# A change to a kernel

A Trainium2 kernel in Tile. Each change is traced through the code before it is run; then its result is given, and at the end why.

## The inputs

From the reference program:

~~~python
D_MODEL = 1024
BATCH = 1
SEQ = 512
DEPTH = 1
HEAD_DIM = D_MODEL // 16
RET_HEADS = 8
NSA_HEADS = 8
NSA_KV_GROUPS = 2
HEADS_PER_GROUP = NSA_HEADS // NSA_KV_GROUPS
RET_WIDTH = RET_HEADS * HEAD_DIM
NSA_WIDTH = NSA_HEADS * HEAD_DIM
MIX_WIDTH = RET_WIDTH + NSA_WIDTH
KV_WIDTH = NSA_KV_GROUPS * HEAD_DIM
RET_CHUNK = 128
RET_ROPE_BASE = 10000.0
NSA_ROPE_BASE = 500000.0
ROPE_DIM = HEAD_DIM // 4
CMP_BLOCK = 32
CMP_STRIDE = 16
CMP_HIDDEN = 256
SLC_BLOCK = 64
SLC_TOPK = 16
WINDOW = 512
NSA_QBLK = 64
NEG = -1e30
BIG = 1e9
EPS = 1e-6
SPLITS = (RET_WIDTH, RET_WIDTH, RET_WIDTH, RET_WIDTH, NSA_WIDTH, 6 * KV_WIDTH, 3 * NSA_HEADS, NSA_WIDTH)
PROJ_WIDTH = sum(SPLITS)
CHUNK = 64
HEAD_DIM_2 = 64
H_SB = 8
H_CH = 8
W_SB = H_SB * HEAD_DIM_2
W_CH = H_CH * HEAD_DIM_2
MIX_WIDTH_2 = W_SB + W_CH
LOOKBACK = 8
BAND = (LOOKBACK + 1) * CHUNK
REL_CLIP = 128
Q_BLOCK = 128
D_FF = 2816
PLE_DIM = 256
NEG_INF = -1e30
_drawn_inputs = setup_inputs
def setup_inputs(seed=0):
    out = dict(first_inputs(seed))
    for name, value in second_inputs(seed + 1).items():
        if name != "x":
            out[name + "_2"] = value
    return out
def setup_inputs(seed=0):
    import zlib
    import numpy as np
    out = dict(_drawn_inputs(seed))
    spreads = {}
    factors = {'g_post': 2.729,
     'cmp_pe_k': 8.0,
     'cmp_w1_k': 2.773,
     'cmp_w2_k': 2.838,
     'cmp_pe_v': 4.865,
     'rel_bias_2': 8.0,
     'g_ffn2_pre_2': 2.855,
     'g_ffn2_post_2': 4.161}
    for name, (base, spread) in spreads.items():
        noise = np.random.default_rng([zlib.crc32(name.encode()), seed]).standard_normal(out[name].shape)
        drawn = base * np.exp(spread * noise) if base else spread * noise
        out[name] = __import__('jax').numpy.asarray(drawn.astype(out[name].dtype))
    for name, factor in factors.items():
        out[name] = (out[name] * factor).astype(out[name].dtype)
    return out
~~~

## The kernel

This version passes the check below. Parts that the changes do not touch are left out, as marked.

~~~python
import heapq
import math
from collections import deque
from contextlib import ExitStack
import numpy as np
import concourse.bass as bass
import concourse.tile as tile
from concourse import mybir
from concourse.bass_utils import run_bass_kernel_spmd as _run
F32 = mybir.dt.float32
F32R = mybir.dt.float32r
I32 = mybir.dt.int32
# ... lines 13 to 16 left out
P = 128
SEQ = 512
D = 1024
NT = SEQ // P
HD = 64
D_FF = 2816
NF = D_FF // P
NC_CMP = 31
# ... lines 25 to 40 stand in the diff
    if a.shape[1] < 1024:
        a = np.concatenate([a, np.zeros((P, 1024 - a.shape[1]), np.float32)], axis=1)
    return a
def _nsa_perm():
    return np.concatenate([np.arange(h * HD, (h + 1) * HD) for p in range(4) for h in (p, p + 4)])
def weight_items():
    items = []
    def tm(name, src, cols, nks, rows=None):
        k0 = 0
        for i, nk in enumerate(nks):
# ... lines 51 to 55 left out
            items.append(((name, i), f))
            k0 += nk
    r = np.arange
    two = [2] * 4
# ... lines 60 to 62 left out
    for j in range(4):
        tm(("mod", j), "w_ada", np.concatenate([r(D + j * 256, D + j * 256 + 256), r(j * 256, j * 256 + 256)]), two)
    for i in range(4):
        for nm, cols in (("rqk0", np.concatenate([r(0, 256), r(512, 768)])), ("kv", r(2560, 2816))):
            def f(inp, i=i, cols=cols):
                return _tm(inp["w_in"][0], cols, 2 * i, 2)
            items.append(((nm, i), f))
    tm("rv", "w_in", r(1024, 1536), two)
    tm("rqk1", "w_in", np.concatenate([r(256, 512), r(768, 1024)]), two)
    tm("gl", "w_in", r(3328, 3352), [8])
    for which in ("k", "v"):
        for i in range(4):
# ... lines 75 to 77 left out
            items.append((("w1" + which, i), f))
    def f2(inp):
        a = np.stack([inp["cmp_w2_" + s][0].reshape(2, P, HD) for s in "kv"])
        a = a.transpose(2, 0, 1, 3).reshape(P, 256)
        return np.concatenate([a, np.zeros((P, 768), np.float32)], axis=1)
    items.append((("w2", 0), f2))
    for h in range(2):
        c0 = 2 * D + h * 512
        tm(("ada", 2, h), "w_ada", r(c0, c0 + 512), two)
    tm("nq", "w_in", 2048 + perm, two)
    tm("kvsw", "w_in", r(2560 + 256, 2560 + 768), two)
# ... lines 89 to 93 left out
    for h in range(2):
        tm(("wo", h), "w_out", r(h * 512, h * 512 + 512), two, rows=out_rows)
# ... lines 96 to 102 left out
    def pair(nm, c0, i):
        tm((nm, i), "w_in_2", r(c0 + i * P, c0 + (i + 1) * P), [8])
# ... lines 105 to 107 left out
    tm("va", "w_in_2", r(1024, 1536), two)
# ... lines 109 to 114 left out
    tm("vb", "w_in_2", r(2560, 3072), two)
# ... lines 116 to 118 left out
    for h in range(2):
        tm(("wo2", h), "w_out_2", r(h * 512, h * 512 + 512), two)
    ffn(2)
    for h in range(2):
        tm(("pg", h), "w_ple_gate_2", r(h * 512, h * 512 + 512), two)
    return items
ITEMS = weight_items()
ITEM_NAMES = [n for n, _ in ITEMS]
SIDE = ("w1k", "w1v", "w2")
ITEM_WHOLE = [n[0][0] in ("mod", "ada") for n in ITEM_NAMES]
ITEM_STREAM = [1 if n[0] in SIDE or w else 0 for n, w in zip(ITEM_NAMES, ITEM_WHOLE)]
WIDTH = {"kv": 512, "gl": 192, "w2": 256}
ITEM_WIDTH = [WIDTH.get(n[0], 1024) for n in ITEM_NAMES]
# ... lines 132 to 138 stand in the diff
    z = np.zeros((P, 64), f)
    z[:, 0:32] = np.power(f(10000.0), -(np.arange(32, dtype=f) / f(32)))[None]
    z[:, 32:40] = np.power(f(500000.0), -(np.arange(8, dtype=f) / f(8)))[None]
    z[:, 40] = (i >= 31)
    a = np.zeros((P, 1024), f)
    a[:, 0:128] = (i[:, None] <= i[None, :])
    a[:, 128 + 384:640] = np.where(i[None, :] <= i[:, None], 0.0, BIG)
# ... lines 146 to 148 left out
    gq = np.exp(t[:, None] * lg[None, :]) * HD ** -0.5
    gk = np.exp(-t[:, None] * lg[None, :])
    dec = np.stack([np.concatenate([gq[:, g * 4:g * 4 + 4], gk[:, g * 4:g * 4 + 4]], axis=1) for g in range(2)], axis=1)
    a[:, 768:832] = dec.reshape(NT, P, 16).transpose(1, 0, 2).reshape(P, 64)
# ... lines 153 to 164 stand in the diff
    host = {k: np.asarray(v) for k, v in inp.items()}
    out = {"wpack": np.stack([fn(host) for _, fn in ITEMS])}
    out["x"] = f("x")[0]
# ... lines 168 to 170 left out
    kp = np.zeros(P, np.int32)
    kp[:64] = np.concatenate([pos[n], pos[n]])
    out["pos"] = np.ascontiguousarray(np.concatenate([pos.reshape(NT, P).T, kp[:, None]], axis=1))
# ... lines 174 to 184 left out
    rb = f("rel_bias_2")[0]
# ... lines 186 to 188 left out
    out["rb"] = np.ascontiguousarray(rb[:, idx].transpose(1, 0, 2))
    out["rbf"] = np.ascontiguousarray(np.broadcast_to(rb[:, 256][None, :], (P, 8)))
    out["pt"] = np.ascontiguousarray(f("p_2")[0, 0].T.reshape(2, P, SEQ).transpose(1, 0, 2))
    out["k0"], out["k1"], out["k2"], out["ident"] = const_tables()
    return out
WINDOW, WARM, COLD = 3413.0, 0.7, 0.39
class Order:
# ... lines 196 to 202 left out
    def __init__(self, prog):
        self.tc, self.slots, self.follow = prog.tc, prog.slots, prog.follow
        block = max(prog.nc.python_module().functions[0].blocks, key=lambda b: len(b.instructions))
        self.ins = [i for i in block.instructions if not i.opcode.startswith("Tile")]
# ... lines 207 to 211 left out
        self.before = self.depend()
# ... lines 213 to 221 left out
        return int(np.prod([n for _, n in list(ap.ap)[1:]]))
    def space(self, ap):
        return self.slots.get(ap.tensor.name, ("D", 0))[0][0]
    def ns(self, i, e):
        src, dst = self.views(i.ins), self.views(i.outs)
# ... lines 227 to 231 left out
        if e == "PE":
            return (n if src[0].dtype != F32 else 4 * n if n > P else 256) / 2.4
        wide = [x for x in src if self.free_size(x) > 1]
        m = max([n] + [self.free_size(x) for x in wide])
        ptr = len(src) - len(wide)
        sbuf = all(self.space(x) == "s" for x in src + dst)
        if e == "Activation":
            return 51 + 42 * (self.space(src[0]) == "s") + m / 1.2 + 93 * (len(src) + len(dst) - 2)
        if e == "Pool":
            if m == 1:
# ... lines 242 to 248 stand in the diff
    def box(self, ap):
        name, off, dims = ap.tensor.name, ap.offset, [list(x) for x in ap.ap]
        if name not in self.slots:
# ... lines 252 to 256 left out
    def depend(self):
        before = [set() for _ in self.ins]
        turn = [set() for _ in self.ins]
        held, seen, users, was, first = {}, {}, {}, {}, {}
        for i, ins in enumerate(self.ins):
            acc = [(self.box(x), w) for w, xs in enumerate((ins.ins, ins.outs)) for x in self.views(xs)]
            for (slot, t, p0, p1, f0, f1), w in acc:
                if held.get(slot) != t:
                    was[t], held[slot], seen[t], users[t] = held.get(slot), t, [], []
# ... lines 266 to 282 left out
        runs = []
        for i, ins in enumerate(self.ins):
            if self.eng[i] != "Activation":
                continue
            s = self.SETS.get(str(ins.func).split(".")[-1]) if self.views(ins.outs) else "load"
# ... lines 288 to 306 left out
    def schedule(self, before, behind, prio, hop, gated=False):
        slow, window, use, carry = gated, 0, 0.0, 0.0
# ... lines 309 to 311 left out
        free = dict.fromkeys(engines, 0)
# ... lines 313 to 354 left out
        when = {}
# ... lines 356 to 371 left out
        self.items = [i for i, w in enumerate(ITEM_STREAM) if w == which]
# ... lines 373 to 376 left out
        self.raw, self.hl = {}, {}
# ... lines 378 to 380 left out
        self.margin, self.when = plan
# ... lines 382 to 405 left out
    def free(self, name):
        k = self.live.pop(name)
        self.until[k] = self.when.get(name, (0, 0))[1]
        self.idle.append(k)
# ... lines 410 to 418 left out
class Prog:
# ... lines 420 to 442 left out
    def U(self, shape, dt=F32, s="u"):
        return self.take(self.au, shape, dt, s)
    def S(self, shape, dt=F32, s="s"):
        return self.take(self.as_, shape, dt, s)
    def B(self, s="b"):
        return self.take(self.ab, [P, 512], F32, s)
    def free(self, *tiles):
        for t in tiles:
            if isinstance(t, (list, tuple)):
                self.free(*t)
            else:
                arena, name = self.own.pop(t.tensor.name)
                arena.free(name)
    def fifo(self, shape, dt, name, tag, bufs):
        t = self.sb.tile(shape, dt, name=name, tag=tag, bufs=bufs)
        k = self.turn[tag] = self.turn.get(tag, -1) + 1
# ... lines 459 to 462 left out
    def C(self, shape, dt=F32, s="c"):
        n = self.name(s)
        return self.fifo(shape, dt, n, "sc_" + n, 1)
    def wtile(self, st, kind, dt, u=False):
        if st.which or u:
            return self.U([P, 1024], dt, kind)
        n = {"raw": st.n_raw, "wh": st.n_hl, "wl": st.n_hl}[kind]
        return self.fifo([P, 1024], dt, self.name(kind), "sw_" + kind, n)
    def dma_item(self, st):
        i = st.items[st.dma_at]
        w = ITEM_WIDTH[i]
        u = not st.which and len(st.raw) - len(st.raw_u) >= st.n_raw
        if u:
            st.raw_u.add(st.dma_at)
        t = self.wtile(st, "raw", F32, u)
        self.loads[i] = self.nc.sync.dma_start(t[:, :w], self.a["wpack"][i][:, :w]).ins.name
        st.raw[st.dma_at] = t
        st.dma_at += 1
    def pump(self, st, lim_dma=None, lim_split=None):
        n = len(st.items)
        if self.hold is not None and not st.which:
            lim_split = self.hold
        while True:
            ready = st.split_at < n and st.split_at in st.raw and (lim_split is None or st.split_at < lim_split)
            if ready and st.held + len(st.hl) - len(st.early) < st.n_hl:
                self.split_item(st)
            elif ready and len(st.early) < self.early and len(self.au.idle) >= self.reserve + 2:
                st.early.add(st.split_at)
# ... lines 491 to 495 left out
    def room(self, st):
        if len(st.raw) - len(st.raw_u) < st.n_raw:
            return True
        return not st.which and len(st.raw_u) < self.early_raw and len(self.au.idle) >= self.reserve + 1
    def split_item(self, st):
        w = ITEM_WIDTH[st.items[st.split_at]]
        raw = st.raw.pop(st.split_at)
        if ITEM_WHOLE[st.items[st.split_at]]:
            st.hl[st.split_at] = (raw,)
# ... lines 505 to 510 stand in the diff
        nm = nm[0] if isinstance(nm, tuple) else nm
        pool = not self.auto or (u and POOL_EARLY) or nm in POOL_SPLIT
        eng = self.nc.gpsimd if pool else self.nc.vector
        eng.tensor_tensor(l[:, :w], raw[:, :w], h[:, :w].bitcast(F32), op=ALU.subtract)
        if st.which or st.split_at in st.raw_u:
            st.raw_u.discard(st.split_at)
            self.free(raw)
        st.hl[st.split_at] = (h, l)
        st.split_at += 1
    def get(self, name):
        st = self.streams[ITEM_STREAM[ITEM_AT[name]]]
        i = st.at
        assert ITEM_NAMES[st.items[i]] == name, (ITEM_NAMES[st.items[i]], name)
        if i not in st.hl:
            assert st.held + len(st.hl) - len(st.early) < st.n_hl
            if i not in st.raw:
                self.dma_item(st)
            self.split_item(st)
        st.at += 1
        st.held += 1
        return st.hl.pop(i)
    def put(self, name, it, **kw):
        i = ITEM_AT[name]
        st = self.streams[ITEM_STREAM[i]]
        st.held -= 1
        i = st.items.index(i)
        if st.which or i in st.early:
# ... lines 538 to 541 left out
    def mm3(self, out, ah, al, bh, bl, start, stop):
        mm = self.nc.tensor.matmul
        mm(out, ah, bh, start=start, stop=False)
        mm(out, ah, bl, start=False, stop=False)
        mm(out, al, bh, start=False, stop=stop)
    def mm3f(self, out, ah, al, bh, bl, start, stop):
        mm = self.nc.tensor.matmul
        mm(out, ah, bh, start=start, stop=False)
        mm(out, al, bh, start=False, stop=False)
        mm(out, ah, bl, start=False, stop=stop)
    def tm_group(self, name, nks, lhs, banks, ncols=512, blk=2, tail=None, done=None, used=None):
# ... lines 553 to 557 left out
        for lo, hi in zip(cuts[:-1], cuts[1:]):
            if lo == hi:
                continue
            its = {i: self.get((name, i)) for i in range(lo, hi)}
            for t in range(len(banks)):
                for i in range(lo, hi):
                    h, l = its[i]
                    for kk in range(nks[i]):
                        k = int(ks[i]) + kk
                        ah, al = lhs(k, t)
                        c = slice(kk * ncols, (kk + 1) * ncols)
                        self.mm3(banks[t][:, :ncols], ah, al, h[:, c], l[:, c], k == 0, k == last)
# ... lines 570 to 577 left out
    def fm_part(self, it, xh, xl, bank, ks, c0=0, c1=512):
# ... lines 579 to 599 left out
        it = self.get((name, 0))
        yield from self.fm_part(it, xh, xl, bank, range(8))
        self.put((name, 0), it)
    def tr4(self, src, dh, dl, t, n=4, keep=False):
# ... lines 604 to 614 left out
    def stack_q(self, q, src, scale=1.0):
# ... lines 616 to 626 left out
        nc.vector.tensor_tensor(kl, src, k[0].bitcast(F32), op=ALU.subtract)
# ... lines 628 to 633 left out
    def two(self, s):
# ... lines 635 to 637 left out
        src = self.a[s]
# ... lines 639 to 653 left out
        b.xh = b.xl = None
# ... lines 655 to 663 left out
        nc.scalar.activation(junk, src, AF.Square, scale=1.0 / 32, accum_out=b.ss[:, t, h:h + 1])
# ... lines 665 to 688 left out
        src = b.x[t] if b.gnext is None else b.fg[t]
# ... lines 690 to 767 left out
class Part1(Prog):
    def k1s(self, key, w):
        return self.k1[:, C1[key]:C1[key] + w]
# ... lines 771 to 807 left out
        for src, dst, w0, n, c in ((cos, self.cosd, 0, 4, 32), (sin, self.sind, 0, 4, 32),
                                   (cos, self.cos16, 128, 5, 8), (sin, self.sin16, 128, 5, 8)):
# ... lines 810 to 871 left out
        self.ident = self.C([P, P], F32, "ident")
# ... lines 873 to 888 left out
        self.eps5, self.eps6 = self.C([P, 1], F32, "eps5"), self.C([P, 1], F32, "eps6")
        nc.gpsimd.memset(self.eps5, 1e-5)
        nc.gpsimd.memset(self.eps6, EPS)
        self.ones = self.C([P, P], F32, "ones")
# ... lines 893 to 897 left out
        self.xh, self.xl = [], []
# ... lines 899 to 1009 left out
    def rot_group(self, g, banks):
# ... lines 1011 to 1013 left out
        for t in range(NT):
# ... lines 1015 to 1018 left out
            for j in range(4):
                nc.tensor.transpose(b[:, j * P:(j + 1) * P], Af[:, j * P:(j + 1) * P], self.ident)
            self.free(A)
            c = slice(t * P, (t + 1) * P)
# ... lines 1023 to 1028 left out
    def rot16(self, qs, n, t, rows=P):
        nc = self.nc
        ab = self.S([P, 2, n, 16], F32, "nab")
# ... lines 1032 to 1034 left out
        nc.vector.tensor_tensor(A, qs[:, :, 0:16], cs[:, None, :].to_broadcast([rows, n, 16]), op=ALU.mult)
        for a in range(2):
            nc.vector.tensor_tensor(Bt[:, :, a * 8:(a + 1) * 8], qs[:, :, (1 - a) * 8:(2 - a) * 8],
                                    sn[:, a, :][:, None, :].to_broadcast([rows, n, 8]), op=ALU.mult)
        nc.vector.tensor_tensor(qs[:, :, 0:16], A, Bt, op=ALU.add)
        self.free(ab)
    def kv_out(self, bk):
        nc = self.nc
        self.K2 = self.U([P, 2, 2, 256], F32, "K2")
        for kv in range(2):
            for g in range(2):
                for par in range(2):
                    src = bk[kv][g * 64:(g + 1) * 64, :].rearrange("p (m two) -> p m two", two=2)[:, :, par]
                    dst = self.K2[par * 64:(par + 1) * 64, kv, g, :]
                    if kv == 0:
                        nc.scalar.activation(dst, src, AF.Copy)
# ... lines 1051 to 1054 left out
    def proj_rv(self):
# ... lines 1056 to 1058 left out
        def done(t):
# ... lines 1060 to 1063 left out
            vs = self.S([P, 8, 64], F32, "vs")
            nc.vector.tensor_tensor(vs, v3, m[:, :, None].to_broadcast([P, 8, 64]), op=ALU.subtract)
            self.free(banks[t])
            for g in range(2):
                d, s = self.rv[g][t // 2][:, t % 2], vs[:, g * 4:g * 4 + 4]
                nc.scalar.activation(d[:, :, 0:64], s, AF.Copy)
                nc.vector.tensor_tensor(d[:, :, 64:128], s, d[:, :, 0:64].bitcast(F32), op=ALU.subtract)
# ... lines 1071 to 1073 left out
        banks = self.rqk1 = Banks(self, "rqk1")
        yield from self.tm_group("rqk1", [2] * 4, self.lhs_x, banks)
    def proj_gl(self):
# ... lines 1077 to 1096 stand in the diff
        nc = self.nc
        self.nq = [self.two("nq") for _ in range(2)]
        banks = Banks(self, "nq")
        qs = {}
        def done(t):
            qs[t] = self.S([P, 8, 64], F32, "nqs")
            nc.scalar.activation(qs[t], banks[t].rearrange("p (h c) -> p h c", h=8), AF.Copy, scale=-HD ** -0.5)
# ... lines 1104 to 1106 left out
        for t in range(NT):
            b = self.B("tp")
            for j in range(4):
                nc.tensor.transpose(b[:, j * P:(j + 1) * P], qs[t].rearrange("p h c -> p (h c)")[:, j * P:(j + 1) * P],
                                    self.ident)
# ... lines 1112 to 1117 left out
    def proj_kvsw(self):
# ... lines 1119 to 1122 left out
        def done(t):
# ... lines 1124 to 1126 left out
            ks = kss[t] = self.S([P, 4, 64], F32, "ks")
            nc.scalar.activation(ks.rearrange("p (s g) c -> p s (g c)", s=2), v[:, :, 0, :], AF.Copy)
            vv = v[:, :, 1, :].rearrange("p s (g c) -> p s g c", g=2)
            vh = self.vsw[t // 2][:, t % 2, :, :, 0:64]
            nc.scalar.activation(vh, vv, AF.Copy)
            nc.vector.tensor_tensor(self.vsw[t // 2][:, t % 2, :, :, 64:128], vv, vh.bitcast(F32), op=ALU.subtract)
# ... lines 1133 to 1136 left out
        for t in range(NT):
            b = self.B("tp")
            for j in range(2):
                nc.tensor.transpose(b[:, j * P:(j + 1) * P], kss[t].rearrange("p h c -> p (h c)")[:, j * P:(j + 1) * P],
                                    self.ident)
# ... lines 1142 to 1147 left out
    def windows(self, kv):
# ... lines 1149 to 1151 left out
        for g in range(2):
            src = self.K2[:, kv, g, :]
            win = bass.AP(tensor=src.tensor, offset=src.offset, ap=[list(src.ap[0]), [1, 16], [8, NC_CMP]])
            nc.vector.tensor_tensor(Ff[:, :, g, 0:NC_CMP], win, self.pe[:, kv, :, None].to_broadcast([P, 16, NC_CMP]), op=ALU.add)
        fs = [self.U([P, 8, 2, 64], F32R, "Fhl") for _ in range(2)]
        for u in range(2):
            v = Ff[:, u * 8:(u + 1) * 8].rearrange("p m g n -> p m (g n)")
            nc.scalar.activation(fs[u][:, :, 0, :], v, AF.Copy)
            nc.vector.tensor_tensor(fs[u][:, :, 1, :], v, fs[u][:, :, 0, :].bitcast(F32), op=ALU.subtract)
        self.free(Ff)
        return fs
    def compress(self):
# ... lines 1164 to 1167 left out
        for kv, nm in enumerate("kv"):
# ... lines 1169 to 1202 left out
            hh, hl = hb[:, 0], hb[:, 1]
# ... lines 1204 to 1210 left out
        wh, wl = it = self.get(("w2", 0))
        outs = []
        for kv in range(2):
            b = self.B("w2")
            hh, hl = hid[kv][:, 0], hid[kv][:, 1]
            M = 64 if kv == 0 else 128
            for j in range(2):
                c = slice(kv * 128 + j * 64, kv * 128 + (j + 1) * 64)
                sel = (lambda z: z[:, j].rearrange("p r n -> p (r n)")[:, 0:M])
# ... lines 1220 to 1230 left out
        for g in range(2):
# ... lines 1232 to 1234 left out
            for x in (r, o):
                nc.scalar.activation(d[x, 0, :], tp[0:64, c], AF.Copy)
            nc.vector.tensor_tensor(d[r, 1, :], tp[0:64, c], d[0:64, 0, :].bitcast(F32), op=ALU.subtract)
        self.vcr = self.C([P, 128], F32R, "vcr")
        nc.scalar.activation(self.vcr[:, 0:64], outs[1][:, 0:64], AF.Copy)
        nc.vector.tensor_tensor(self.vcr[:, 64:128], outs[1][:, 0:64], self.vcr[:, 0:64].bitcast(F32), op=ALU.subtract)
        self.free(tp, outs)
        yield
    def gate_row(self):
        nc = self.nc
        self.gpost = self.row("g_post")
        for h in range(2):
# ... lines 1247 to 1249 left out
            nc.tensor.matmul(b, self.ones, m, start=True, stop=True)
            self.free(m)
            c = slice(h * 512, (h + 1) * 512)
# ... lines 1253 to 1261 left out
    def new_pt(self):
        return self.U([P, 1024], F32R, "pth"), self.U([P, 1024], F32R, "ptl"), self.S([P, 2, 256], F32R, "ptz")
    def pt_split(self, pt, piece, src, eng=None):
        nc = self.nc
        H, L, Z = pt
        h, l = {"X": (H[:, 0:512], L[:, 0:512]), "Y": (H[:, 512:1024], L[:, 512:1024]), "Z": (Z[:, 0, :], Z[:, 1, :])}[piece]
        nc.scalar.activation(h, src, AF.Copy)
        (eng or nc.vector).tensor_tensor(l, src, h.bitcast(F32), op=ALU.subtract)
# ... lines 1270 to 1277 left out
    def fixup(self, bank, o, half):
        nc = self.nc
        r, q = slice(half * 64, half * 64 + 64), slice(64 - half * 64, 128 - half * 64)
        tmp = self.S([P, 512], F32, "fx")
        nc.scalar.activation(tmp[r, :], bank[q, :], AF.Copy)
        nc.vector.tensor_tensor(o[r, :], bank[r, :], tmp[r, :], op=ALU.add)
        self.free(tmp, bank)
    def qk_t(self, bank, c0, jb, q, k, kl, rows, first=True):
        qc = slice(jb * P, 512)
        kc = slice(jb * P, (jb + 1) * P)
        o = bank[:, c0:c0 + 512 - jb * P]
        mm = self.nc.tensor.matmul
        skip = not first
        mm(o, k[:, kc], q[:, qc], start=first, stop=False, skip_group_check=skip)
        mm(o, kl[rows, kc], q[rows, qc], start=False, stop=True, skip_group_check=skip)
    def square(self, r, o, first, pool=False):
        nc = self.nc
        sq = r if first else self.S([P, 512], F32, "sq")
# ... lines 1296 to 1299 left out
        if not first:
            (nc.gpsimd if pool else nc.vector).tensor_tensor(r, r, sq, op=ALU.add)
            self.free(sq)
# ... lines 1303 to 1309 stand in the diff
        nc.scalar.activation(w, r, AF.Square)
        nc.vector.scalar_tensor_tensor(w, b, count * eps, w, op0=ALU.add, op1=ALU.mult)
        self.free(b)
        nc.gpsimd.tensor_scalar(w, w, -0.5 / count, 1.5, op0=ALU.mult, op1=ALU.add)
        return w
# ... lines 1315 to 1321 stand in the diff
        o_ret = self.o_ret[g]
        def scores(h, piece):
            p, r = h // 2, slice(64 * (h % 2), 64 * (h % 2) + 64)
            qk = rq[h % 2][:, p], rq[2 + h % 2][:, p], rq[4][:, p]
            b = self.B("rs")
            if piece == "Y":
# ... lines 1328 to 1330 left out
                nc.vector.tensor_tensor(d, d, rmask[:, None, :].to_broadcast([P, 2, P]), op=ALU.mult)
                self.pt_split(pts[h], "Y", b)
            else:
                jb = 0 if piece == "X" else 2
                self.qk_t(b, 0, jb, *qk, r)
                nc.vector.tensor_tensor(b[:, 0:P], b[:, 0:P], rmask, op=ALU.mult)
                self.pt_split(pts[h], piece, b[:, 0:512 - jb * P])
# ... lines 1338 to 1340 left out
            self.av(b, pts.pop(h), lambda jb: self.rv[g][jb // 2][:, jb % 2, h, :], True, True)
            self.fixup(b, o_ret[:, h // 2], h % 2)
# ... lines 1343 to 1349 stand in the diff
        for h in range(5):
            if h < 4:
# ... lines 1352 to 1359 left out
            if h < 4:
                scores(h, "Y")
# ... lines 1362 to 1368 left out
    def sm_scores(self, st, it, q, k, kl, rows, add):
        nc = self.nc
        n = (it + 1) * P
        c = slice(it * P, (it + 1) * P)
# ... lines 1373 to 1377 left out
        nc.vector.tensor_tensor_reduce(pr, b[:, :n], add(it), 1.0, BIG, op0=ALU.add, op1=ALU.min, accum_out=m[:, it, 0:1])
        self.free(b)
        nc.scalar.activation(pr, pr, AF.Exp, bias=m[:, it, 0:1], scale=-1.0, accum_out=m[:, it, 2:3])
# ... lines 1381 to 1386 left out
    def sm_trans(self, st, piece):
# ... lines 1388 to 1391 left out
        if piece == "X":
            bl = [(0, it) for it in range(4)]
        elif piece == "Y":
# ... lines 1395 to 1397 left out
        for n, (jb, it) in enumerate(bl):
            nc.tensor.transpose(b[:, n * P:(n + 1) * P], st["p"][it][:, jb * P:(jb + 1) * P], self.ident)
        self.pt_split(st["pt"], piece, b[:, 0:len(bl) * P])
        self.free(b)
    def sm_pipeline(self, units):
        prev = None
        for u in chain(units, [None]):
            if u is not None:
                u["m"] = self.T([P, NT, 4], "sm")
                u["pr"] = [self.S([P, 512], F32, "pr") for _ in range(3)]
# ... lines 1408 to 1431 left out
        nc.scalar.activation(e, glf, AF.Exp, scale=-1.0)
# ... lines 1433 to 1522 left out
        self.xh, self.xl = self.mh, self.ml
# ... lines 1524 to 1585 left out
    def used_x(self):
        xh, xl = self.xh, self.xl
        def used(k):
            if k % 2:
                self.free(xh[k // 2], xl[k // 2])
        return used
class Part2(Part1):
    def ffn(self, n, gnext):
        nc = self.nc
        ah, al = [], []
        def act(i, bg, bu):
# ... lines 1597 to 1599 left out
            s = self.S([P, 512], F32, "silu")
# ... lines 1601 to 1604 left out
            nc.scalar.activation(h, s, AF.Copy)
            nc.vector.tensor_tensor(l, s, h.bitcast(F32), op=ALU.subtract)
# ... lines 1607 to 1612 left out
        for i in range(first, NF):
            b = []
            for nm in "gu":
                b.append(self.B("gu"))
                run_all(self.fm_tile((f"{nm}{n}", i), self.xh, self.xl, b[-1]))
            act(i, *b)
        self.free(self.xh, self.xl)
        grow = self.row(f"g_ffn{n}_post_2")
        nc.gpsimd.tensor_scalar(grow, grow, 0.5, 1.0, op0=ALU.mult, op1=ALU.mult)
        def lhs(k, t):
            c = slice(t * P, (t + 1) * P)
            return ah[k // 2][:, k % 2, c], al[k // 2][:, k % 2, c]
        def used(k):
            if k % 2:
                self.free(ah[k // 2], al[k // 2])
# ... lines 1628 to 1638 stand in the diff
        else:
            self.stack_k([x[:, i] for x in tiles[2:4]], tiles[4][:, i], b)
            self.double_k([x[:, i] for x in tiles[2:4]])
        self.free(b)
    def qk2(self, nm, scale, half, halves=False):
        tiles = self.qk[nm, half] = [self.U([P, 2, 512], F32R, "qk") for _ in range(5)]
        names = [(z, z + nm, half * 2 + i, i) for i in range(2) for z in "qk"]
        if halves:
            _, bs = self.first_halves([((w, j), 0) for _, w, j, _ in names], nm)
            for b, (z, _, _, i) in zip(bs.values(), names):
                self.qk_out(tiles, z, i, b, scale)
                self.ready.add((nm, half * 2 + i))
        else:
            for z, w, j, i in names:
                b = self.B(nm)
                yield from self.fm_tile((w, j), self.xh, self.xl, b)
                self.qk_out(tiles, z, i, b, scale)
                if z == "k":
                    self.ready.add((nm, half * 2 + i))
    def v2(self, nm):
# ... lines 1659 to 1661 left out
        def done(t):
            v3 = banks[t].rearrange("p (h c) -> p h c", h=8)
            for hh in range(2):
                d = vt[hh][t // 2][:, t % 2]
                s = v3[:, hh * 4:hh * 4 + 4]
                nc.scalar.activation(d[:, :, 0:64], s, AF.Copy)
                nc.vector.tensor_tensor(d[:, :, 64:128], s, d[:, :, 0:64].bitcast(F32), op=ALU.subtract)
            self.free(banks[t])
        yield from self.tm_group(nm, [2] * 4, self.lhs_x, banks, done=done)
    def head(self, nm, h):
# ... lines 1672 to 1674 left out
        p, r = (h // 2) % 2, slice(64 * (h % 2), 64 * (h % 2) + 64)
        return (t[h % 2][:, p], t[2 + h % 2][:, p], t[4][:, p]), r
    def vop(self, nm, h):
        return lambda jb: self.v[nm][h // 4][jb // 2][:, jb % 2, h % 4, :]
# ... lines 1679 to 1687 stand in the diff
            s["T"], s["TZ"] = self.U([P, 1024], F32, "st"), self.S([P, 256], F32, "stz")
            s["t"] = {"X": s["T"][:, 0:512], "Y": s["T"][:, 512:1024], "Z": s["TZ"]}
            H, L, Z = s["sp"] = self.new_pt()
            s["sph"] = {"X": H[:, 0:512], "Y": H[:, 512:1024], "Z": Z[:, 0, :]}
            s["spl"] = {"X": L[:, 0:512], "Y": L[:, 512:1024], "Z": Z[:, 1, :]}
            for piece in "YZX":
                b = s["b"][piece] = self.B("z")
# ... lines 1695 to 1701 stand in the diff
                nc.scalar.activation(t, t, AF.Exp)
                nc.scalar.activation(t, t, AF.Ln, bias=1.0)
                yield
            for piece in "YZX":
# ... lines 1706 to 1714 stand in the diff
        def acc(h):
            s = st[h]
            for piece in "YZX":
                b = s["b"][piece]
                for jb in ((3, 1) if piece == "Y" else ((2,) if piece == "Z" else (0,))):
                    c0 = pos[jb][1]
                    for j2 in range(jb, 4):
                        pc, s0 = pos[j2]
                        n = 512 - P * j2
                        w = tri if j2 == jb else ones
                        o = b[:, c0 + (j2 - jb) * P:c0 + 512 - jb * P]
                        for src in (s["sph"], s["spl"]):
                            mm(o, w, src[pc][:, s0:s0 + n], start=False, stop=True, skip_group_check=True)
# ... lines 1728 to 1733 stand in the diff
                self.pt_split(s["sp"], piece, s["t"][piece], nc.gpsimd if ST_A else nc.vector)
            self.free(s["T"], s["TZ"])
        def out(h):
# ... lines 1737 to 1742 left out
        for h in todo + [None]:
# ... lines 1744 to 1749 left out
            while gs:
                for g in list(gs):
                    try:
                        next(g)
                        yield
                    except StopIteration:
# ... lines 1756 to 1762 stand in the diff
            def begin():
                bt = bias["t"] = self.S([P, 512], F32, "bias")
                nc.gpsimd.memset(bt[:, 0:256], 0.0)
                nc.vector.tensor_scalar(bt[:, 256:512], self.rb[h // 4][:, h % 4, :], self.rbf[:, h:h + 1], -1.0,
                                        op0=ALU.subtract, op1=ALU.mult)
                nc.gpsimd.tensor_tensor(bt[:, 384:512], bt[:, 384:512], bm, op=ALU.add)
# ... lines 1769 to 1776 left out
            return dict(qk=qk, rows=rows, add=lambda it: bias["t"][:, 512 - (it + 1) * P:512], gate=None, begin=begin,
                        finish=finish)
        yield from self.sm_pipeline(unit(h) for h in heads)
    def norm2(self, r):
        w = self.feature_rstd(r, self.ones, 512, EPS, self.eps6)
        self.nc.vector.tensor_tensor(r, r, w, op=ALU.mult)
        self.free(w)
    def mixed2(self, o, r, gc, xh, xl):
        nc = self.nc
        for i in range(4):
            t = o[i // 2][:, i % 2]
            nc.vector.scalar_tensor_tensor(t, t, gc[:, i:i + 1], r, op0=ALU.mult, op1=ALU.mult)
            h, l = xh[i // 2][:, i % 2], xl[i // 2][:, i % 2]
            nc.scalar.activation(h, t, AF.Copy)
            nc.vector.tensor_tensor(l, t, h.bitcast(F32), op=ALU.subtract)
        self.free(o)
    def ple(self):
        nc = self.nc
        pp = [self.U([P, 1024], F32, "pp") for _ in range(NT)]
        for t in range(NT):
# ... lines 1797 to 1801 left out
        def half(t, h, bank):
            s = self.S([P, 512], F32, "sg")
            c = slice(h * 512, (h + 1) * 512)
# ... lines 1805 to 1816 left out
    def part2(self):
# ... lines 1818 to 1825 left out
        run_all(self.qk2("a", HD ** -0.5, 0, halves=True))
# ... lines 1827 to 1832 left out
        f = self.fill = self.qk2("a", HD ** -0.5, 1)
# ... lines 1834 to 1839 left out
        f = chain(self.qk2("b", -HD ** -0.5, 0), vb())
# ... lines 1841 to 1845 left out
        gc = self.C([P, 8], F32, "gc")
        nc.sync.dma_start(gc, self.a["gout"])
        self.rbf = self.C([P, 8], F32, "rbf")
        nc.sync.dma_start(self.rbf, self.a["rbf"])
        self.rb = [self.U([P, 4, 256], F32, "rb") for _ in range(2)]
        for i in range(2):
            nc.sync.dma_start(self.rb[i], self.a["rb"][:, i * 4:(i + 1) * 4, :])
        self.o_b = [self.U([P, 2, 512], F32, "ob") for _ in range(2)]
        def fill():
# ... lines 1855 to 1858 left out
            yield from self.qk2("b", -HD ** -0.5, 1)
            self.free(self.xh, self.xl)
            self.xh, self.xl = self.new_x()
            self.mixed2(self.o_a, sq[:, 0], gc[:, 0:4], self.xh[0:2], self.xl[0:2])
            self.wo2 = self.out_begin("wo2", 4, self.lhs_of(self.xh, self.xl))
# ... lines 1864 to 1866 left out
        f = self.fill = fill()
        self.weave(self.band(range(0, 8)), f, W_BAND)
# ... lines 1869 to 1879 stand in the diff
        self.ffn(2, None)
# ... lines 1881 to 1887 stand in the diff
    pass
def program(nc, tc, a, out, stop=None, dump=None, plan=None, rehearse=False):
# ... lines 1890 to 1901 left out
def tensors(nc, arrays):
    a = {n: nc.dram_tensor(f"in_{n}_dram", v.shape, mybir.dt.from_np(v.dtype), kind="ExternalInput").ap()
         for n, v in arrays.items()}
    return a, nc.dram_tensor("out_0_dram", (SEQ, D), F32, kind="ExternalOutput").ap()
def rehearse(new, arrays, margins=MARGINS):
    when = {}
# ... lines 1908 to 1916 left out
def kernel(**inputs):
# ... lines 1918 to 1926 left out
    r = _run(nc, [{f"in_{n}_dram": v for n, v in arrays.items()}], core_ids=[0])
    return r.results[0]["out_0_dram"].reshape(1, SEQ, D)
~~~

## The check

Each version is built for the chip and then run in the instruction-level simulator with its race detector on. The run must end, and the outputs must be finite and agree with the reference within bounds. A version can fail by a data race, a semaphore race, a deadlock, NaN or inf, wrong values, a read of memory that it has not written, or a refusal by the build. The simulator fills memory that was never written with NaN and refuses most reads of bytes that still belong to an earlier tile. Tile gives a tile its slot at its first write; tiles of one tag take their slots in the order in which the code first writes them, while other ready work may be reordered; a deadlock over slots is found when the kernel is built. The race detector takes semaphore waits and drains, with what follows from them, as order. Queue order serves between TensorE's matmuls and transposes, except in the row-tile case below; on another engine it does not order a compute instruction's write after an earlier compute instruction's read, whatever the distance. It also counts as data races, when nothing orders them, two engines on one PSUM bank and 32-partition quadrant, reads included; two matmuls from different row tiles of one tiling mode into one bank and quadrant; and two Pool instructions in which different Q7 cores both read or both write the same 16 partitions, the cores being counted from each operand's start partition. A wait on an engine's compute instruction covers its earlier compute instructions. Most reads of SBUF or PSUM bytes last written under another tensor's name are refused, padding included.

## Change 1, to the kernel above

~~~diff
--- before.py
+++ after.py
@@ -25,16 +25,17 @@
 NEG = -1e30
 BIG = 1e30
 EPS = 1e-6
-N_UNITS, N_SMALL = 34, 11
+N_UNITS, N_SMALL = 33, 12
 W_ROT, W_RET0, W_RET1, W_CMP, W_NSA, W_ST0, W_ST1, W_BAND = 2.0, 3.0, 2.4, 1.0, 0.4, 1.0, 2.0, 0.6
 LAG, EARLY, EARLY_RAW, NEXT = 2, 4, 3, 6
 BEFORE, RESERVE = 0, 8
 POOL_EARLY = 1
 POOL_SPLIT = {}
 ST_H, ST_L, ST_A, RB = 0, 0, 0, 0
-PP_BEFORE = 2
+PP_BEFORE = 4
 PP_AT = 0
-MARGINS = [2000] * 3
+VAR = 1
+MARGINS = [3000] * 5
 def _tm(w, cols, k0, nk):
     a = w[k0 * P:(k0 + nk) * P, cols]
     a = a.reshape(nk, P, a.shape[1]).transpose(1, 0, 2).reshape(P, -1)
@@ -132,7 +133,6 @@
 ITEM_AT = {n: i for i, n in enumerate(ITEM_NAMES)}
 C0 = dict(inv_r=0, inv_n=32, vis=40)
 C1 = dict(rmask=0, cm=128, ones64=640, dec=768, cmask=832)
-C2 = dict(sneg=0, tri=128, ones=256, bmask=384, onesf=512)
 def const_tables():
     f = np.float32
     i = np.arange(P)
@@ -153,12 +153,9 @@
     n = np.arange(32)
     ok = (16 * n[None, :] + 31 <= t[:, None]) & (n[None, :] < NC_CMP)
     a[:, 832:960] = np.where(ok, 0.0, BIG).reshape(NT, P, 32).transpose(1, 0, 2).reshape(P, 128)
-    b = np.zeros((P, 640), f)
-    b[:, 0:128] = np.where(i[:, None] < i[None, :], 0.0, NEG)
+    b = np.zeros((P, 256), f)
+    b[:, 0:128] = np.where((i[:, None] // 64 >= i[None, :] // 64), 0.0, BIG)
     b[:, 128:256] = np.where(i[:, None] >= i[None, :], -1.0, 0.0)
-    b[:, 256:384] = -1.0
-    b[:, 384:512] = np.where((i[:, None] // 64 >= i[None, :] // 64), 0.0, BIG)
-    b[:, 512:640] = 1.0
     return z, a, b, np.eye(P, dtype=f)
 def layout(inp):
     f = lambda s: np.asarray(inp[s])
@@ -242,7 +239,13 @@
                 return 464 if i.opcode == "TensorTensor" else 98 + 83 * (len(src) or -1)
             if i.opcode == "TensorCopy":
                 return 119 + 3.34 * m
-            return 147 + 2.1 * m if i.opcode == "TensorTensor" else 98 + m / 1.2 + 83 * (ptr + 1 - (not wide))
+            if i.opcode == "TensorScalarPtr" and len(src) == 1:
+                return 161 + m / 1.2
+            if "AffineSelect" in i.opcode:
+                return 128 + m / 1.1
+            if i.opcode == "Memset":
+                return 36 + m / 1.2
+            return 147 + 2.1 * m if i.opcode == "TensorTensor" else 78 + m / 1.2 + 83 * (ptr + 1 - (not wide))
         if i.opcode == "Reciprocal":
             return 68 + 6.26 * m
         return 68 + 61 * ptr + m / 0.96 / (2 if sbuf and len(wide) == 1 and i.opcode != "TensorReduce" else 1)
@@ -505,6 +508,14 @@
             st.split_at += 1
             return
         u = st.split_at in st.early
+        if ITEM_NAMES[st.items[st.split_at]][0] == "gl":
+            t = self.wtile(st, "wh", F32R, u)
+            v, r = t[:, :2 * w].rearrange("p (k z c) -> p k z c", k=8, z=2), raw[:, :w].rearrange("p (k c) -> p k c", k=8)
+            self.nc.scalar.activation(v[:, :, 0, :], r, AF.Copy)
+            self.nc.vector.tensor_tensor(v[:, :, 1, :], r, v[:, :, 0, :].bitcast(F32), op=ALU.subtract)
+            st.hl[st.split_at] = (t,)
+            st.split_at += 1
+            return
         h, l = self.wtile(st, "wh", F32R, u), self.wtile(st, "wl", F32R, u)
         self.nc.scalar.activation(h[:, :w], raw[:, :w], AF.Copy)
         nm = ITEM_NAMES[st.items[st.split_at]][0]
@@ -1077,20 +1088,23 @@
         self.gl = self.C([P, NT, 24], F32, "gl")
         nc = self.nc
         b = self.B("gl")
-        h, l = it = self.get(("gl", 0))
+        w, = it = self.get(("gl", 0))
         for k in range(8):
-            c = slice(k * 24, (k + 1) * 24)
-            self.mm3(b[0:24, :], h[:, c], l[:, c], self.xh[k // 2][:, k % 2, :], self.xl[k // 2][:, k % 2, :], k == 0, k == 7)
+            c = slice(k * 48, (k + 1) * 48)
+            nc.tensor.matmul(b[0:48, :], w[:, c], self.xh[k // 2][:, k % 2, :], start=k == 0, stop=False)
+            nc.tensor.matmul(b[0:48, :], w[:, c], self.xl[k // 2][:, k % 2, :], start=False, stop=k == 7)
             yield
         self.put(("gl", 0), it)
         g = self.S([P, 512], F32, "gl")
-        nc.scalar.activation(g[0:24, :], b[0:24, :], AF.Copy)
+        nc.scalar.activation(g[0:48, :], b[0:48, :], AF.Copy)
         self.free(b)
         b = self.B("gl")
         for t in range(NT):
-            nc.tensor.transpose(b[:, t * 24:(t + 1) * 24], g[0:24, t * P:(t + 1) * P], self.ident[0:24, 0:24])
+            nc.tensor.transpose(b[:, t * 48:(t + 1) * 48], g[0:48, t * P:(t + 1) * P], self.ident[0:48, 0:48])
         self.free(g)
-        nc.vector.tensor_copy(self.gl.rearrange("p t c -> p (t c)"), b[:, 0:NT * 24])
+        v = b[:, 0:NT * 48].rearrange("p (t z c) -> p t z c", t=NT, z=2)
+        nc.vector.tensor_copy(self.gl, v[:, :, 0, :])
+        nc.vector.tensor_tensor(self.gl, self.gl, v[:, :, 1, :], op=ALU.add)
         self.free(b)
         yield
     def proj_nq(self):
@@ -1303,7 +1317,15 @@
     def feature_rstd(self, r, sel, count, eps, epsc):
         nc = self.nc
         b = self.B("var")
-        nc.tensor.matmul(b, sel, r, start=True, stop=True)
+        if sel.dtype == F32R:
+            h, l = self.S([P, 512], F32R, "vh"), self.S([P, 512], F32R, "vl")
+            nc.scalar.activation(h, r, AF.Copy)
+            nc.gpsimd.tensor_tensor(l, r, h.bitcast(F32), op=ALU.subtract)
+            nc.tensor.matmul(b, sel, h, start=True, stop=False)
+            nc.tensor.matmul(b, sel, l, start=False, stop=True)
+            self.free(h, l)
+        else:
+            nc.tensor.matmul(b, sel, r, start=True, stop=True)
         nc.scalar.activation(r, b, AF.Ln, scale=1.0 / count, bias=epsc)
         nc.scalar.activation(r, r, AF.Exp, scale=-0.5)
         w = self.S([P, 512], F32, "newton")
@@ -1315,7 +1337,9 @@
     def retention(self, g):
         nc = self.nc
         rmask = self.k1s("rmask", 128)
-        ones64 = self.k1s("ones64", 128)
+        if not g:
+            self.ones64 = self.C([P, P], F32R, "ones64")
+            nc.scalar.activation(self.ones64, self.k1s("ones64", 128), AF.Copy)
         self.o_ret.append(self.U([P, 2, 512], F32, "oret"))
         pts = {}
         rq = self.rq[g]
@@ -1343,7 +1367,7 @@
         def norm(p):
             r = self.S([P, 512], F32, "sq")
             self.square(r, o_ret[:, p], True)
-            w = self.feature_rstd(r, ones64, HD, 1e-5, self.eps5)
+            w = self.feature_rstd(r, self.ones64 if VAR else self.k1s('ones64', 128), HD, 1e-5, self.eps5)
             nc.gpsimd.tensor_tensor(o_ret[:, p], o_ret[:, p], r, op=ALU.mult)
             nc.vector.tensor_tensor(o_ret[:, p], o_ret[:, p], w, op=ALU.mult)
             self.free(r, w)
@@ -1628,11 +1652,11 @@
         self.out_end(self.out_begin(f"d{n}", NF // 2, lhs), grow, lambda t: self.xs[t], gnext and self.row(gnext), used)
     def load_k2(self):
         nc = self.nc
-        self.k2 = self.U([P, 640], F32, "k2")
+        self.k2 = self.C([P, 256], F32, "k2")
         nc.sync.dma_start(self.k2, self.a["k2"])
-        self.k2r = self.U([P, 512], F32R, "k2r")
-        nc.scalar.activation(self.k2r[:, 0:384], self.k2[:, 0:384], AF.Copy)
-        nc.scalar.activation(self.k2r[:, 384:512], self.ident, AF.Copy)
+        self.k2r = self.C([P, 256], F32R, "k2r")
+        nc.scalar.activation(self.k2r[:, 0:128], self.k2[:, 128:256], AF.Copy)
+        nc.scalar.activation(self.k2r[:, 128:256], self.ones, AF.Copy, scale=-1.0)
     def qk_out(self, tiles, z, i, b, scale):
         if z == "q":
             self.stack_q([x[:, i] for x in tiles[0:2]], b, scale)
@@ -1679,9 +1703,13 @@
     def stick(self, heads):
         nc = self.nc
         mm = nc.tensor.matmul
-        sneg, tri, ones, idr = (self.k2r[:, i * P:(i + 1) * P] for i in range(4))
+        tri, ones = self.k2r[:, 0:128], self.k2r[:, 128:256]
         pos = {0: ("X", 0), 1: ("Y", 0), 2: ("Z", 0), 3: ("Y", 384)}
         st = {}
+        def mask(t, piece):
+            two = piece == "Y"
+            d = t.rearrange("p (a c) -> p a c", a=4)[:, 0:4:3, :] if two else t[:, 0:P]
+            nc.gpsimd.affine_select(d, d, [[0, 2], [1, P]] if two else [[1, P]], ALU.is_ge, 0.0, base=-1, channel_multiplier=-1)
         def zs(h):
             qk, r = self.head("a", h)
             s = st[h] = {"b": {}}
@@ -1695,7 +1723,6 @@
                 for jb in ((1, 3) if piece == "Y" else ((2,) if piece == "Z" else (0,))):
                     c0 = pos[jb][1]
                     self.qk_t(b, c0, jb, *qk, r, first=c0 == 0)
-                    mm(b[:, c0:c0 + P], idr, sneg, start=False, stop=True, skip_group_check=True)
                 w = 256 if piece == "Z" else 512
                 t = s["t"][piece]
                 nc.vector.tensor_scalar(t, b[:, :w], 80.0, None, op0=ALU.min)
@@ -1706,9 +1733,10 @@
                 w = 256 if piece == "Z" else 512
                 t, b = s["t"][piece], s["b"][piece]
                 nc.vector.tensor_tensor(t, b[:, :w], t, op=ALU.max)
+                mask(t, piece)
                 h_, l_ = s["sph"][piece], s["spl"][piece]
                 if ST_H:
-                    nc.gpsimd.tensor_scalar(h_, t, 1.0, None, op0=ALU.mult)
+                    nc.gpsimd.tensor_scalar(h_, t, 1.0, 1.0, op0=ALU.mult, op1=ALU.mult)
                 else:
                     nc.vector.tensor_copy(h_, t)
                 (nc.gpsimd if ST_L else nc.vector).tensor_tensor(l_, t, h_.bitcast(F32), op=ALU.subtract)
@@ -1728,6 +1756,7 @@
                 w = 256 if piece == "Z" else 512
                 t = s["t"][piece]
                 nc.scalar.activation(t, b[:, :w], AF.Exp)
+                mask(t, piece)
                 self.free(b)
                 yield
             for piece in "XYZ":
@@ -1756,7 +1785,7 @@
                         gs.remove(g)
     def band(self, heads):
         nc = self.nc
-        bm = self.k2[:, 384:512]
+        bm = self.k2[:, 0:128]
         def unit(h):
             qk, rows = self.head("b", h)
             bias = {}
@@ -1869,11 +1898,10 @@
         run_all(f)
         release("b", 0)
         release("b", 1)
-        self.free(self.rb, self.k2r)
+        self.free(self.rb)
         self.norm2(sq[:, 1])
         self.mixed2(self.o_b, sq[:, 1], gc[:, 4:8], self.xh[2:4], self.xl[2:4])
         self.free(sq)
-        self.free(self.k2)
         if self.stop == "mixed2":
             return
         self.out_end(self.wo2, self.row("g_mix_post_2"), lambda t: self.xs[t], self.row("g_ffn2_pre_2"), self.used_x())
@@ -1881,7 +1909,7 @@
         self.ple()
         assert all(st.at == len(st.items) for st in self.streams)
 def DOUBLE(nc):
-    return lambda o, x: nc.gpsimd.tensor_scalar(o, x.bitcast(F32), 1.0, None, op0=ALU.mult)
+    return lambda o, x: nc.gpsimd.tensor_scalar(o, x.bitcast(F32), 1.0, 1.0, op0=ALU.mult, op1=ALU.mult)
 def SCALE_ENGINE(nc):
     return nc.gpsimd
 class Rehearsed(Exception):
~~~

### Trace

**Step 1. Hunks in order.**
- Constants: units 34→33, small slots 11→12, `PP_BEFORE`, `VAR`, `MARGINS` of five.
- `C2` dropped. `k2` shrinks to [128,256]: band mask in 0:128, triangle of -1 in 128:256.
- `ns`: new cost estimates for Pool.
- `split_item`: a branch for "gl", one `wh` tile with hi and lo interleaved.
- `proj_gl`: 48 output rows, two matmuls per k, a sum at the end.
- `feature_rstd`: F32R split with two new small tiles, `vh` and `vl`.
- `retention`: `ones64` as an F32R constant.
- `load_k2`: `k2` and `k2r` move from units to constants.
- `stick`: the mask matmul goes; Pool `affine_select` on SBUF instead.
- `band`: mask from `self.k2[:, 0:128]`. Frees of `k2`, `k2r` removed.
- `DOUBLE`: second multiply by 1.0.

**Step 2. k2 layout.** `load_k2` loads 256 columns from an array of 256. `k2r[:, 0:128]` copies `k2[:, 128:256]`, which holds -1 where i >= j, as the old `tri` did. `k2r[:, 128:256]` is `self.ones` times -1.0, the old -1 block, provided `self.ones` is all ones. Its memset is left out, but `norm2` sums over features with it and `gate_row` multiplies by it. `bm = self.k2[:, 0:128]` holds the block mask formerly at 384:512. The old onesf columns have no printed reader.

**Step 3. Lifetime of k2 and k2r.** Both come from `self.C`, whose tag is unique with `bufs` 1, and which registers nothing printed for `free`. Both free calls are removed with the move; keeping them would have failed at `self.own.pop`. No slot is shared.

**Step 4. The gl split.** w = 192. `t[:, :384]` views as k=8, z=2, c=24; `raw[:, :192]` views as k=8, c=24. ScalarE writes z=0, VectorE writes z=1 from raw minus hi. All 384 columns are written. In `proj_gl`, k=0 reads 0:48, k=3 reads 144:192, k=7 reads 336:384, each 24 hi then 24 lo columns. Nothing unwritten is read.

**Step 5. The gl accumulation.** The first matmul has `start=k == 0`, the last `stop=k == 7`. Output rows 0:48 touch quadrants 0 and 1 in both matmuls, so the start clears both and the rest add. Rows 0:24 get hi·(xh+xl), rows 24:48 lo·(xh+xl). The sum is the old result plus the tiny lo·xl term.

**Step 6. The gl transposes.** Each takes [48,128] with a 48×48 identity into columns t*48; the last ends at 192. `v` views 192 as t=4, z=2, c=24. The copy reads z=0, the add reads z=1 with `self.gl` from SBUF. That is one PSUM tensor input, which the Trainium skill's PSUM page allows; two would read the second as zeros. The copy-to-add dependency on VectorE is an ordinary tracked one.

**Step 7. Does the early return in `split_item` skip bookkeeping?** Yes: the branch returns before `st.raw_u.discard(...)` and `self.free(raw)`. The gl item is in stream 0, so this matters only if its raw tile came from the unit arena, meaning `len(st.raw) - len(st.raw_u) >= st.n_raw` when it was loaded. Then one unit would stay owned, and `room` would count one tile too many as unit-held. One consequence is a lost 4 KiB unit out of 33, not stale data: an owned slot is never reused. Part 2 meanwhile gives back two units by moving `k2` and `k2r`, against one removed. `n_raw`, the occupancy then and the arena's failure path are left out, so exhaustion does not follow from the printed lines. It stays a risk.

**Step 8. Skipped wl tile.** `fifo` keeps its turn per tag, so `sw_wl` merely gets one tile fewer. `held` counts items and still bounds wh tiles by `n_hl`. The one-element tuple passes through `get` intact; the freeing lines of `put` are left out.

**Step 9. `feature_rstd`.** `h` is written by ScalarE, `l` by Pool from SBUF `r` and `h`; no PSUM operand reaches Pool. Two matmuls, start then stop, fill the bank. `r` is overwritten by `Ln` only after `h` and `l` have read it, a write-after-read that Tile tracks. Both are freed before `newton` is taken, so the peak is two smalls beside `r` against one before; `N_SMALL` rises by one. `norm2` passes F32 `self.ones` and takes the old branch.

**Step 10. `ones64`.** It is made when `retention(0)` starts, by an F32R-writing activation. `retention(1)` reads `self.ones64`; the weave lines are left out, but `self.o_ret.append` followed by `self.o_ret[g]` already requires group 0 to begin first.

**Step 11. The stick mask geometry.** The select keeps where -1 - p + j >= 0, so j > p; the old `sneg` was 0 where i < j. Same set. Piece X: jb 0, diagonal 0:128. Z: jb 2, 0:128. Y: `a=4`, `0:4:3` picks blocks 0 and 3, columns 0:128 (jb 1) and 384:512 (jb 3). The pattern has step 0 over the two blocks and 1 over columns, matching [128,2,128].

**Step 12. Mask values.** Old masked softplus was max(-1e30, ln(1+0)) = 0; the new fill is 0.0. After the second Exp the old value was exp(-1e30) = 0; the fill is 0.0 again. Could masked exp overflow? There b stays z itself, since `tri` at m >= j sums only zeroed rows and earlier blocks do not contribute. It needs z above 88; scaled scores of normalised inputs make that unlikely.

**Step 13. PSUM group without the identity matmul.** For Y, jb 1 starts the bank, then its second matmul adds; jb 3 goes with `start=False` into columns 384:512, whose bits were cleared, so it overwrites, then adds. Both K=64 matmuls of a head use the same `rows`, so no second row tile enters the bank. `acc` later adds with `start=False` as before.

**Step 14. Pool operands.** `t` lies in `st` or `stz`, both SBUF. `mask` works in place with input and output on the same partitions, so each Q7 core stays on its own 16. Its neighbours on VectorE, Pool and ScalarE touch the same tile, so Tile adds waits. `DOUBLE` multiplies by 1.0 twice, value unchanged.

**Step 15. Space.** Units -4 KiB, smalls +2 KiB, constants +2.5 KiB: about +0.5 KiB. The full total cannot be formed.

**Step 16. Forecast.** No certain fault follows. The riskiest new access is the in-place select on the Y piece, closed by `0:4:3` against `pos`. What remains is a possible unit leak in the gl branch and an unseen space total. The version is expected to pass.

Verdict before the run: it passes the check (chance of passing: 80 in 100).

### Result

The version passed the check.

## Why change 1 passed

A near version was refused by the build:

~~~text
AssertionError: tensor_tensor on nc.gpsimd: min with in0 dt.float32, in1 dt.float32 and out dt.float32 has no Pool-engine datapath: with a floating-point out the Pool engine runs only pow, or add, subtract and mult on floating-point inputs (neuron-cc: NCC_IBIR766 "the Pool engine only supports pow/add/subtract/mult for float TensorTensor", or NCC_IXCG966 / NCC_IXCG083 when in0 is a 32- or 64-bit integer); use nc.vector.tensor_tensor
  line 736, in weave: next(main)
  line 1758, in stick: next(g)
  line 1712, in zs: mask(t, piece)
  line 1688, in mask: ST_M(nc).tensor_tensor(d, d, k, op=ALU.min)
~~~

From that version to this one (the hunks that bear on the fault; 8 others are left out):

~~~diff
--- before.py
+++ after.py
@@ -153,8 +154,7 @@
     ok = (16 * n[None, :] + 31 <= t[:, None]) & (n[None, :] < NC_CMP)
     a[:, 832:960] = np.where(ok, 0.0, BIG).reshape(NT, P, 32).transpose(1, 0, 2).reshape(P, 128)
-    b = np.zeros((P, 384), f)
-    b[:, 0:128] = np.where(i[:, None] < i[None, :], 3e38, 0.0)
-    b[:, 128:256] = np.where((i[:, None] // 64 >= i[None, :] // 64), 0.0, BIG)
-    b[:, 256:384] = np.where(i[:, None] >= i[None, :], -1.0, 0.0)
+    b = np.zeros((P, 256), f)
+    b[:, 0:128] = np.where((i[:, None] // 64 >= i[None, :] // 64), 0.0, BIG)
+    b[:, 128:256] = np.where(i[:, None] >= i[None, :], -1.0, 0.0)
     return z, a, b, np.eye(P, dtype=f)
 def layout(inp):
@@ -1301,5 +1318,13 @@
         nc = self.nc
         b = self.B("var")
-        nc.tensor.matmul(b, sel, r, start=True, stop=True)
+        if sel.dtype == F32R:
+            h, l = self.S([P, 512], F32R, "vh"), self.S([P, 512], F32R, "vl")
+            nc.scalar.activation(h, r, AF.Copy)
+            nc.gpsimd.tensor_tensor(l, r, h.bitcast(F32), op=ALU.subtract)
+            nc.tensor.matmul(b, sel, h, start=True, stop=False)
+            nc.tensor.matmul(b, sel, l, start=False, stop=True)
+            self.free(h, l)
+        else:
+            nc.tensor.matmul(b, sel, r, start=True, stop=True)
         nc.scalar.activation(r, b, AF.Ln, scale=1.0 / count, bias=epsc)
         nc.scalar.activation(r, r, AF.Exp, scale=-0.5)
@@ -1626,8 +1653,8 @@
     def load_k2(self):
         nc = self.nc
-        self.k2 = self.C([P, 384], F32, "k2")
+        self.k2 = self.C([P, 256], F32, "k2")
         nc.sync.dma_start(self.k2, self.a["k2"])
         self.k2r = self.C([P, 256], F32R, "k2r")
-        nc.scalar.activation(self.k2r[:, 0:128], self.k2[:, 256:384], AF.Copy)
+        nc.scalar.activation(self.k2r[:, 0:128], self.k2[:, 128:256], AF.Copy)
         nc.scalar.activation(self.k2r[:, 128:256], self.ones, AF.Copy, scale=-1.0)
     def qk_out(self, tiles, z, i, b, scale):
@@ -1678,13 +1705,10 @@
         mm = nc.tensor.matmul
         tri, ones = self.k2r[:, 0:128], self.k2r[:, 128:256]
-        keep = self.k2[:, 0:128]
         pos = {0: ("X", 0), 1: ("Y", 0), 2: ("Z", 0), 3: ("Y", 384)}
         st = {}
         def mask(t, piece):
-            if piece == "Y":
-                d, k = t.rearrange("p (a c) -> p a c", a=4)[:, 0:4:3, :], keep[:, None, :].to_broadcast([P, 2, P])
-            else:
-                d, k = t[:, 0:P], keep
-            ST_M(nc).tensor_tensor(d, d, k, op=ALU.min)
+            two = piece == "Y"
+            d = t.rearrange("p (a c) -> p a c", a=4)[:, 0:4:3, :] if two else t[:, 0:P]
+            nc.gpsimd.affine_select(d, d, [[0, 2], [1, P]] if two else [[1, P]], ALU.is_ge, 0.0, base=-1, channel_multiplier=-1)
         def zs(h):
             qk, r = self.head("a", h)
@@ -1762,5 +1786,5 @@
     def band(self, heads):
         nc = self.nc
-        bm = self.k2[:, 128:256]
+        bm = self.k2[:, 0:128]
         def unit(h):
             qk, rows = self.head("b", h)
@@ -1886,7 +1910,5 @@
         assert all(st.at == len(st.items) for st in self.streams)
 def DOUBLE(nc):
-    return lambda o, x: nc.gpsimd.tensor_scalar(o, x.bitcast(F32), 1.0, None, op0=ALU.mult)
-def ST_M(nc):
-    return nc.gpsimd
+    return lambda o, x: nc.gpsimd.tensor_scalar(o, x.bitcast(F32), 1.0, 1.0, op0=ALU.mult, op1=ALU.mult)
 def SCALE_ENGINE(nc):
     return nc.gpsimd
~~~

The easiest place to break was the new mask in `stick`. It must zero the diagonal triangle on Pool, on float32 tiles, with an operation that engine has. The near version did it with `ST_M(nc).tensor_tensor(d, d, k, op=ALU.min)`, where `ST_M` returned `nc.gpsimd` and `keep` held 3e38 or 0. The build refused it: the message says that with a floating-point output a Pool `tensor_tensor` runs only pow, or add, subtract and mult on floating-point inputs. That rule comes from the message.

This version replaces the line with `nc.gpsimd.affine_select(d, d, ..., ALU.is_ge, 0.0, base=-1, channel_multiplier=-1)`. It has no second tensor and no `min`, and the build accepted it. It keeps `t` where j - p - 1 >= 0 and fills 0.0 elsewhere, the same set as the removed `sneg`. With `keep` gone, the table shrinks to 256 columns. `load_k2` reads the triangle from `128:256` and `band` the block mask from `0:128`, both matching `const_tables`.

The other new Pool `tensor_tensor`, in `feature_rstd`, is a subtract, which the message's list allows. `t` lies in SBUF, so the PSUM page's ban on GpSimd is kept.

On a chip. No chip run of this version is shown, and a pass in the simulator leaves that open.

The trace in hindsight. The forecast was right. Steps 11 and 12 decided the values, steps 2 and 14 the constants and memory. Step 14 checked memory and partitions but not whether Pool has the operation, which is what refused the near version.

Step 13 is false: "Both K=64 matmuls of a head". A head has four, one per `jb`, two of them in Y; each follows a matmul on `k[:, kc]` over all 128 partitions.

Step 7's skipped `self.free(raw)` is in the passing version too; the result shows only that it broke nothing here. The space doubt of step 15 is settled for this build. Steps 3, 7, 8 and 10 rested partly on left-out lines, and step 12's bound on scores was a guess.

To carry over. When masking moves from TensorE or VectorE to Pool, check the ALU operation against what Pool runs on float32, not only that the operands lie in SBUF. Then check that the select's base and multipliers give the old mask's set and fill.
